# A change to a kernel

A Trainium2 kernel in raw Bass. Each change is traced through the code before it is run; then its result is given, and at the end why.

## The inputs

From the reference program:

~~~python
D_MODEL = 2048
BATCH = 1
SEQ = 256
DEPTH = 1
DEC_BATCH = 8
DEC_SEQ = 4
PAST_LEN = 2048
PAGE_SIZE = 128
D_MIX = D_MODEL
D_RG = D_MIX // 2
D_SC = D_MIX - D_RG
RG_HEADS = 16
RG_HEAD_DIM = D_RG // RG_HEADS
RG_CONV_W = 4
RG_C = 8.0
SC_GROUPS = 16
SC_CONV_W = 3
D_IN = 2 * D_RG + 3 * D_SC
N_MEM = 256
XA_HEADS = 4
XA_HEAD_DIM = D_MODEL // XA_HEADS
N_GROUPS = 4
EXPERTS_PER_GROUP = 4
N_EXPERTS = N_GROUPS * EXPERTS_PER_GROUP
TOP_K = 2
D_FF = D_MODEL // 4
EPS = 1e-6
kernel_name = "hymba_rglru_shortconv_memxattn_hmoe_step"
~~~

The reference program's inputs, by name, type and shape:

~~~text
x_prompt: float32 [1, 256, 2048]
x_sample: float32 [8, 4, 2048]
state_rglru_h: float32 [1, 8, 1024]
state_rglru_conv: float32 [1, 8, 3, 1024]
state_sconv: float32 [1, 8, 2, 1024]
cache_mem_k: float32 [1, 8, 256, 4, 512]
cache_mem_v: float32 [1, 8, 256, 4, 512]
mem_prompt: float32 [1, 256, 2048]
norm_mix: float32 [1, 2048]
w_in: float32 [1, 2048, 5120]
rg_conv_w: float32 [1, 4, 1024]
rg_conv_b: float32 [1, 1024]
rg_w_a: float32 [1, 16, 64, 64]
rg_b_a: float32 [1, 1024]
rg_w_x: float32 [1, 16, 64, 64]
rg_b_x: float32 [1, 1024]
rg_lambda: float32 [1, 1024]
sc_conv_w: float32 [1, 3, 1024]
norm_rg_out: float32 [1, 1024]
norm_sc_out: float32 [1, 1024]
w_out: float32 [1, 2048, 2048]
norm_xattn: float32 [1, 2048]
norm_mem: float32 [1, 2048]
xa_w_q: float32 [1, 2048, 2048]
xa_w_k: float32 [1, 2048, 2048]
xa_w_v: float32 [1, 2048, 2048]
xa_w_o: float32 [1, 2048, 2048]
norm_moe: float32 [1, 2048]
router_group_w: float32 [1, 2048, 4]
router_group_b: float32 [1, 4]
router_expert_w: float32 [1, 2048, 16]
router_expert_b: float32 [1, 16]
expert_w_gate: float32 [1, 16, 2048, 512]
expert_w_up: float32 [1, 16, 2048, 512]
expert_w_down: float32 [1, 16, 512, 2048]
norm_final: float32 [2048]
~~~

## The kernel

This version passes the check below. Parts that the changes do not touch are left out, as marked.

~~~python
import math
from contextlib import ExitStack
import numpy as np
import concourse.bass as bass
from concourse import mybir
ALU = mybir.AluOpType
# ... lines 7 to 12 stand in the diff
TP = 256
NB, ST = 8, 4
T = TP + NB * ST
RG = D // 2
GB = RG // P
CW, SW = 4, 3
NM = 256
NH = 4
# ... lines 21 to 26 stand in the diff
SCALE = 1.0 / math.sqrt(D // NH)
XP = TP + NB * (CW - 1 + ST) + CW - 1
XO = XP - (CW - 1)
UP = TP + NB * (SW - 1 + ST) + SW - 1
UO = UP - (SW - 1)
# ... lines 32 to 37 stand in the diff
               ("norm_rg_out", 1), ("norm_sc_out", 1), ("state_rglru_conv", NB * (CW - 1)),
               ("state_rglru_h", NB), ("state_sconv", NB * (SW - 1)), ("norm_final", 2)):
    ROWS[_n] = _r
    _r += _c
NROWS = _r
S_CONV, S_H, S_SC = 0, (1 + NB) * (CW - 1), (1 + NB) * CW
# ... lines 44 to 63 stand in the diff
    def __init__(self, sem):
        self.sem, self.n, self.i, self.per = sem, 0, None, 0
    def tick(self, ins, by=1):
        ins.then_inc(self.sem, by)
        self.n += by
        return ins
    def value(self, n=None):
        n = self.n if n is None else n
# ... lines 72 to 77 stand in the diff
        self.i = None
def build(nc, a, o):
    ctx = ExitStack()
    with ctx:
        def sb(name, shape, dt=F32):
            return ctx.enter_context(nc.sbuf_tensor(name, shape, dt))
        def sem(name):
            return ctx.enter_context(nc.semaphore(name))
        ring = sb("ring", [P, SLOTS, KT * TW])
        xT = sb("xT", [P, DB, T])
        hT = sb("hT", [P, DB, T])
        mT = sb("mT", [P, DB, NM])
        kv_stage = sb("kv_stage", [P, 2, 2, TW])
        vec = sb("vec", [P, GB, NROWS])
        ident = sb("ident", [P, P])
        mean_d = sb("mean_d", [P, P])
        mean_g = sb("mean_g", [P, P])
        ones = sb("ones", [P, P])
        rstd = sb("rstd", [P, 2, T])
        small = sb("small", [P, 8, GB])
        consts = sb("consts", [P, 8])
# ... lines 99 to 105 stand in the diff
            if len(shape) == 2:
                v = v.rearrange("p (a b) -> p a b", b=shape[1])
            if len(shape) == 3:
                v = v.rearrange("p (a b c) -> p a b c", b=shape[1], c=shape[2])
            return v, at + n
        x_nat, at = cut(0, 3, D)
        mem_nat, at = cut(at, 2, D)
        pack, at = cut(at, RG)
        mem_sq, at = cut(at, DB, NM)
        rgx, at = cut(0, GB, XP)
        gelu, at = cut(at, GB, T)
        scb, at = cut(at, GB, T)
        usc, at = cut(at, GB, UP)
        xc, at = cut(at, GB, XO)
        HG = GB // 2
        gr, at = cut(at, HG, XO)
        gi, at = cut(at, HG, XO)
        ge, at = cut(at, HG, XO)
        gE, at = cut(at, HG, XO)
        sq_mix, _ = cut(at - 4 * HG * XO, DB, T)
        uc, _ = cut(0, GB, UO)
        wbd = kv_stage[:, :, :, :].rearrange("p a b c -> p (a b c)").rearrange("p (a b c) -> p a b c", a=2, b=GB)
        oT = hT
        qT, at = cut(0, DB, T)
        kT, at = cut(at, DB, NM)
# ... lines 131 to 146 stand in the diff
        tile_used = sem("tile_used")
        unit_done = sem("unit_done")
        half_free = [sem("half0_free"), sem("half1_free")]
        x_loaded, mem_loaded, pack_loaded, wbd_loaded, wr_loaded = map(
            sem, ("x_loaded", "mem_loaded", "pack_loaded", "wbd_loaded", "wr_loaded"))
        consts_set, wbd_zeroed = sem("consts_set"), sem("wbd_zeroed")
        dve_step, act_step, pool_step = sem("dve_step"), sem("act_step"), sem("pool_step")
        squares_ready = sem("squares_ready")
        mem_sq_ready = sem("mem_sq_ready")
        h_ready = sem("h_ready")
        root_ready = sem("root_ready")
        m_ready, xc_ready, pads_ready = sem("m_ready"), sem("xc_ready"), sem("pads_ready")
        lam_in, lam_exp = sem("lam_in"), sem("lam_exp")
        clamp_ready, exp_ready, mult_in_ready, mult_ready, scanned = map(
            sem, ("clamp_ready", "exp_ready", "mult_in_ready", "mult_ready", "scanned"))
# ... lines 162 to 168 stand in the diff
        def gain(name, b):
            return vec[:, b % GB, ROWS[name] + b // GB:ROWS[name] + b // GB + 1]
        def plus(n, i, per):
            return n if i is None else n + i * per
        def start_unit(pe, u, i=None, per=0):
            if u >= 2:
                pe.wait_ge(half_free[u % 2], plus(2 * (u // 2), i, per))
        def read_out(eng, u, i=None, per=0):
            eng.wait_ge(half_free[u % 2], plus(2 * (u // 2) + 2, i, per))
        def after_event(eng, e, i=None, per=0):
            eng.wait_ge(unit_done, plus(e + 1, i, per))
        def after_tile(eng, t, i=None, per=0):
            eng.wait_ge(tile_used, plus(t + 1, i, per))
        def bank(u, b):
            return ps[:, 4 * (u % 2) + b, :]
        def half(u, n=T, banks=4):
            return ps[:, 4 * (u % 2):4 * (u % 2) + banks, 0:n]
# ... lines 186 to 189 left out
        def wait_tile(pe, t, i=None, per=8):
            pe.wait_ge(ring_loaded[t % SLOTS], plus(16 * (t // SLOTS + 1), i, 16 * per // SLOTS))
        def tile_of(t):
            return ring[:, t % SLOTS, :].rearrange("p (k n) -> p k n", k=KT)
# ... lines 194 to 197 left out
        w_in, w_out, w_q, w_k, w_v, w_o = (tiles_of(a[n][0]) for n in (
            "w_in", "w_out", "xa_w_q", "xa_w_k", "xa_w_v", "xa_w_o"))
        e_gate = a["expert_w_gate"][0].rearrange("e (g k p) f -> e g p k f", k=KT, p=P)
        e_up = a["expert_w_up"][0].rearrange("e (g k p) f -> e g p k f", k=KT, p=P)
        e_down = a["expert_w_down"][0].rearrange("e (k p) m -> e p k m", p=P)
# ... lines 203 to 206 left out
        def _(sp):
            sp.dma_start(x_nat[:, 0:2, :], a["x_prompt"][0].rearrange("(c p) d -> p c d", p=P)).then_inc(x_loaded, 16)
            sp.dma_start(x_nat[0:NB * ST, 2, :], a["x_sample"].rearrange("b t d -> (b t) d")).then_inc(x_loaded, 16)
            for name, rows in (("norm_mix", 2), ("norm_xattn", 2), ("norm_mem", 2), ("norm_moe", 2), ("rg_conv_w", CW),
# ... lines 211 to 213 left out
                src = a[name]
                if name == "norm_final":
                    src = src.rearrange("(r c) -> r c", c=RG)
                elif name.startswith("norm") and rows == 2:
                    src = src[0].rearrange("(r c) -> r c", c=RG)
                elif name in ("state_rglru_conv", "state_sconv"):
                    src = src[0].rearrange("b r c -> (b r) c")
                elif len(src.shape) == 3:
                    src = src[0]
# ... lines 223 to 225 left out
            for n, name in enumerate(("rg_w_a", "rg_w_x")):
                for e in range(2):
                    src = a[name][0].rearrange("(b two) i j -> two i b j", two=2)[e]
# ... lines 229 to 233 left out
            def load_tile(t, dst, src, i=None, per=8):
                if t >= SLOTS:
                    v = t - SLOTS + 1
                    sp.wait_ge(tile_used, v if i is None else v + i * per)
                sp.dma_start(dst, src).then_inc(ring_loaded[t % SLOTS], 16)
            def load_matrix(name, w, pairs):
# ... lines 240 to 242 left out
                first = 1 if name == "w_in" else 0
                with sp.Fori(first, pairs) as i:
                    for j in range(8):
                        t = TILE[name] + j
                        v = t - SLOTS + 1
                        sp.wait_ge(tile_used, v + i * 8)
# ... lines 249 to 255 left out
            with sp.Fori(0, NB // 2) as i:
                for j in range(8):
                    src = cache[(j // 2) % 2][bass.ds(i * 2 + j // 4, 1), j % 2].rearrange("o p f -> (o p) f")
                    load_tile(TILE["cache"] + j, ring[:, (TILE["cache"] + j) % SLOTS, :], src, i)
            sp.wait_ge(kv_stored[0], 16 * 4)
            sp.wait_ge(kv_stored[1], 16 * 4)
            for j in range(4):
# ... lines 263 to 277 stand in the diff
            nc.gpsimd.memset(ident[:, :], 0.0).then_inc(pool_step, 1)
            pool.wait_ge(pool_step, 1)
            nc.gpsimd.affine_select(out=ident[:, :], in_=ident[:, :], compare_op=ALU.not_equal, fill=1.0, base=0,
                                    pattern=[[-1, P]], channel_multiplier=1).then_inc(consts_set, 1)
            nc.gpsimd.memset(mean_d[:, :], 1.0 / D).then_inc(consts_set, 1)
            nc.gpsimd.memset(mean_g[:, :], 1.0 / RG).then_inc(consts_set, 1)
# ... lines 284 to 289 stand in the diff
                    pool.dma_start(mem_out[n][:, :, g * TW:(g + 1) * TW], kv_stage[:, g % 2, :, :]
                                   ).then_inc(kv_stored[g % 2], 16)
            read_out(pool, UNIT["states"])
            s = states_nat
            def out_rows(name, r0, n):
                dst = o[name][0]
                if len(dst.shape) == 3:
                    dst = dst.rearrange("b r c -> (b r) c")
                pool.dma_start(dst, s[r0:r0 + n, :]).then_inc(states_stored, 16)
            out_rows("p_conv", S_CONV, CW - 1)
            out_rows("s_conv", S_CONV + CW - 1, NB * (CW - 1))
            out_rows("p_h", S_H, 1)
# ... lines 302 to 316 stand in the diff
            def turn(u, src_of, rows, blocks=DB):
                start_unit(pe, u)
                for b in range(blocks):
                    t = nc.tensor.transpose(bank(u, b // 4)[:, b % 4 * P:b % 4 * P + rows], src_of(b),
                                            ident[0:rows, 0:rows])
                t.then_inc(unit_done, 1)
            pe.wait_ge(consts_set, 6)
            pe.wait_ge(x_loaded, 32)
            for c in range(3):
                rows = P if c < 2 else NB * ST
                turn(UNIT["x"] + c, lambda b: x_nat[0:rows, c, b * P:(b + 1) * P], rows)
            pe.wait_ge(mem_loaded, 16)
            for c in range(2):
# ... lines 330 to 337 stand in the diff
                m.then_inc(unit_done, 1)
            pe.wait_ge(squares_ready, 1)
            stat(UNIT["x_stat"], [(mean_d, hT, range(DB), T)])
            pe.wait_ge(mem_sq_ready, 2)
            stat(UNIT["mem_stat"], [(mean_d, mem_sq, range(DB), NM)])
            def project(name, pairs):
                with pe.Fori(0, pairs) as i:
                    for cg in range(2):
                        u = UNIT[name] + cg
                        start_unit(pe, u, i, 2)
                        for g in range(4):
# ... lines 349 to 354 left out
                            m.then_inc(tile_used, 1)
            pe.wait_ge(h_ready, 1)
# ... lines 357 to 359 left out
            for h in range(2):
                for n in range(2):
# ... lines 362 to 365 left out
                    m.then_inc(unit_done, 1)
# ... lines 367 to 450 left out
            m.then_inc(unit_done, 1)
# ... lines 452 to 454 left out
            for hf in range(2):
# ... lines 456 to 462 left out
                m.then_inc(*((tile_used, 2) if hf else (unit_done, 1)))
# ... lines 464 to 468 left out
            pe.wait_ge(h_ready, 4)
# ... lines 470 to 472 left out
            for c in range(3):
                rows = P if c < 2 else NB * ST
                for k in range(DB):
# ... lines 476 to 522 stand in the diff
                m.then_inc(unit_done, 1)
        @block.scalar
        def _(act):
            step = Count(act_step)
            fn, copy = nc.scalar.activation, nc.scalar.copy
            u = UNIT["x"] + 1
            after_event(act, EVENT["x"] + 1)
            copy(quads(xT[:, :, P:2 * P]), from_banks(u)).then_inc(half_free[u % 2], 2)
            for c in range(2):
                u = UNIT["mem"] + c
                after_event(act, EVENT["mem"] + c)
                copy(quads(mT[:, :, c * P:(c + 1) * P]), from_banks(u)).then_inc(half_free[u % 2], 2)
                read_out(act, u)
                fn(mem_sq[:, :, c * P:(c + 1) * P], mT[:, :, c * P:(c + 1) * P], ACT.Square).then_inc(mem_sq_ready, 1)
            u = UNIT["pack"]
            after_event(act, EVENT["pack"])
            copy(vec[:, :, :].rearrange("p (b k) n -> p b k n", k=4), from_banks(u, NROWS)[:, 0:2]
                 ).then_inc(half_free[u % 2], 2)
# ... lines 541 to 548 stand in the diff
            def to_padded(dst, u, g, lead):
                copy(dst[:, 4 * g:4 * g + 4, lead:lead + TP], half(u, TP)).then_inc(half_free[u % 2], 1)
                for b in range(4):
                    m = copy(sample_cols(dst[:, 4 * g + b, lead + TP:], lead, ST),
                             bank(u, b)[:, TP:T].rearrange("p (b t) -> p b t", t=ST))
                m.then_inc(half_free[u % 2], 1)
# ... lines 555 to 558 left out
            for g in range(2):
                u = UNIT["w_in"] + 2 + g
                after_tile(act, TILE["w_in"] + 4 * (2 + g) + 3)
                fn(gelu[:, 4 * g:4 * g + 4, :], half(u), ACT.Gelu_apprx_tanh).then_inc(half_free[u % 2], 2)
# ... lines 563 to 565 left out
            for h in range(2):
                if h:
                    act.wait_ge(scanned, 1)
                for n, (dst, bias) in enumerate(((gr, "rg_b_a"), (gi, "rg_b_x"))):
# ... lines 570 to 574 left out
                    m.then_inc(half_free[u % 2], 2)
# ... lines 576 to 593 left out
            copy(states_nat[0:NSTATE, :].rearrange("p (a b) -> p a b", a=2), half(u, 512, 2)[0:NSTATE]
                 ).then_inc(half_free[u % 2], 2)
            root("xattn_stat", rstd[:, 0, :], bank(UNIT["xattn_stat"], 0)[:, 0:T])
            for g in range(4):
                u = UNIT["w_q"] + g
                after_tile(act, TILE["w_q"] + 4 * g + 3)
                copy(qT[:, 4 * g:4 * g + 4, :], half(u)).then_inc(half_free[u % 2], 2)
            with act.Fori(0, NB // 2) as i:
                for s in range(2):
                    u = UNIT["sample"] + 5 * s
                    after_tile(act, TILE["cache"] + 4 * s, i, 8)
                    copy(quads(kT[:, :, 0:P]), from_banks(u)).then_inc(half_free[u % 2], 2)
                    act.wait_ge(max_ready, s + 1 + i * 2)
                    fn(pr[:, 0, :], bank(u + 2, 0)[:, 0:NM], ACT.Exp, bias=st[:, 1, 0:1], scale=SCALE,
                       accum_out=st[:, 2, 0:1]).then_inc(half_free[u % 2], 2)
            u = UNIT["prompt"]
            after_tile(act, TILE["prompt_kv"])
            copy(quads(kT[:, :, 0:P]), from_banks(u)).then_inc(half_free[u % 2], 2)
            act.wait_ge(max_ready, NB + 1)
            for n in range(2 * NH):
                m = fn(pr[:, n, :], bank(u + 2, n // 2)[:, n % 2 * NM:(n % 2 + 1) * NM], ACT.Exp,
                       bias=st[:, 1, n:n + 1], scale=SCALE, accum_out=st[:, 2, n:n + 1])
            m.then_inc(half_free[u % 2], 2)
            root("moe_stat", rstd[:, 0, :], bank(UNIT["moe_stat"], 0)[:, 0:T])
            act.wait_ge(gate_in, 1)
# ... lines 619 to 634 stand in the diff
        def _(dve):
            step = Count(dve_step)
            v = nc.vector
            tt, ts, stt = v.tensor_tensor, v.tensor_scalar, v.scalar_tensor_tensor
            def then(ins):
                step.tick(ins)
                dve.wait_ge(dve_step, step.value())
            for c, rows in ((0, P), (2, NB * ST)):
                u = UNIT["x"] + c
                after_event(dve, EVENT["x"] + c)
                v.tensor_copy(quads(xT[:, :, c * P:c * P + rows]), from_banks(u, rows)).then_inc(half_free[u % 2], 2)
            for c in range(3):
                read_out(dve, UNIT["x"] + c)
            tt(hT[:, :, :], xT[:, :, :], xT[:, :, :], ALU.mult).then_inc(squares_ready, 1)
# ... lines 649 to 658 stand in the diff
                if ready is not None:
                    m.then_inc(ready, 1)
            apply_norm("norm_mix", UNIT["x_stat"], xT, hT, range(DB), rstd[:, 0, :], T, h_ready)
            apply_norm("norm_mem", UNIT["mem_stat"], mT, mT, range(DB), rstd[:, 1, 0:NM], NM, m_ready)
# ... lines 663 to 726 left out
            for h in range(2):
                blocks = range(HG * h, HG * h + HG)
# ... lines 729 to 748 left out
                for b in range(HG):
                    r = ROWS["state_rglru_h"]
                    at = lambda x: x[:, b, TP:].rearrange("p (b t) -> p b t", t=CW - 1 + ST)[:, :, CW - 2:CW - 1]
# ... lines 752 to 815 left out
            after_tile(dve, TILE["prompt_kv"] + 1)
# ... lines 817 to 826 left out
            v.tensor_copy(pT[:, :, :].rearrange("p c n -> p (c n)").rearrange("p (b n) -> p b n", b=4), half(u + 3, 512)
                          ).then_inc(half_free[(u + 3) % 2], 2)
            for hf in range(2):
                if hf:
                    after_tile(dve, TILE["prompt_kv"] + 3)
                else:
                    after_event(dve, e + 2)
                v.tensor_copy(oT[:, 8 * hf:8 * hf + 8, 0:TP].rearrange("p (b two) n -> p b two n", two=2),
                              half(u + 4 + hf, 512).rearrange("p b (two n) -> p b two n", two=2)
                              ).then_inc(half_free[(u + 4 + hf) % 2], 2)
# ... lines 837 to 840 left out
            def first_max(x, top, onehot, tmp):
# ... lines 842 to 845 left out
                then(tt(onehot, tmp, over(G(15, 1), 4), ALU.is_equal))
            for n in range(4):
                v.memset(w4[:, n:n + 1], 4.0 - n)
            then(v.memset(lg[:, :, :], 0.0))
# ... lines 850 to 855 stand in the diff
            m.then_inc(half_free[u % 2], 2)
            read_out(dve, u)
            first_max(lg[:, :, 0:NG], G(0, 1), G(1), G(2))
            tt(G(3), lg[:, :, 0:NG], over(G(0, 1), 4), ALU.subtract).then_inc(gate_in, 1)
# ... lines 860 to 865 left out
                m = v.tensor_reduce(G(9)[:, c], by_expert[:, c].rearrange("p g j -> p j g"), AX.X, ALU.add)
            then(m)
            first_max(G(9), G(10, 1), G(11), G(2))
            then(stt(out=G(12), in0=G(11), scalar=-1e30, in1=G(9), op0=ALU.mult, op1=ALU.add))
# ... lines 870 to 875 stand in the diff
            then(tt(G(11), G(11), over(G(18, 1), 4), ALU.mult))
            then(tt(G(18, 1), G(18, 1), G(17, 1), ALU.mult))
            then(tt(G(14), G(14), over(G(18, 1), 4), ALU.mult))
            then(tt(G(11), G(11), G(14), ALU.add))
# ... lines 880 to 912 stand in the diff
        'rg_lambda', 'sc_conv_w', 'norm_rg_out', 'norm_sc_out', 'w_out', 'norm_xattn', 'norm_mem', 'xa_w_q',
        'xa_w_k', 'xa_w_v', 'xa_w_o', 'norm_moe', 'router_group_w', 'router_group_b', 'router_expert_w',
        'router_expert_b', 'expert_w_gate', 'expert_w_up', 'expert_w_down', 'norm_final']
_OUTS = [('y_prompt', (1, TP, D)), ('y_sample', (NB, ST, D)), ('p_h', (1, 1, RG)), ('p_conv', (1, 1, CW - 1, RG)),
# ... lines 917 to 934 left out
~~~

## The check

Each version is built for the chip and then run in the instruction-level simulator with its race detector on. The run must end, and the outputs must be finite and agree with the reference within bounds. A version can fail by a data race, a semaphore race, a deadlock, NaN or inf, wrong values, a read of memory that it has not written, or a refusal by the build. The simulator fills memory that was never written with NaN and refuses most reads of bytes that still belong to an earlier tile.

## Change 1, to the kernel above

~~~diff
--- before.py
+++ after.py
@@ -7,6 +7,8 @@
 ACT = mybir.ActivationFunctionType
 AX = mybir.AxisListType
 F32 = mybir.dt.float32
+F32R = mybir.dt.float32r
+I32 = mybir.dt.int32
 P = 128
 D = 2048
 DB = D // P
@@ -21,6 +23,7 @@
 HB = DB // NH
 NG, EG = 4, 4
 NE = NG * EG
+TOP_K = 2
 FF = D // 4
 EPS = 1e-6
 RG_C = 8.0
@@ -32,6 +35,9 @@
 SLOTS = 8
 TW = 512
 KT = 4
+C = 64
+NJ = 2 * -(-((TOP_K * T + NE * (C - 1)) // C) // 2)
+NOWHERE = 1000
 ROWS, _r = {}, 0
 for _n, _c in (("norm_mix", 2), ("norm_xattn", 2), ("norm_mem", 2), ("norm_moe", 2), ("rg_conv_w", CW),
                ("rg_conv_b", 1), ("rg_b_a", 1), ("rg_b_x", 1), ("rg_lambda", 1), ("sc_conv_w", SW),
@@ -44,20 +50,20 @@
 NSTATE = S_SC + (1 + NB) * (SW - 1)
 TILE, _t = {}, 0
 for _n, _c in (("w_in", 40), ("w_k", 16), ("w_v", 16), ("w_out", 16), ("w_q", 16), ("cache", 4 * NB),
-               ("prompt_kv", 4), ("w_o", 16), ("moe", 12 * NE)):
+               ("prompt_kv", 4), ("w_o", 16), ("moe", 24)):
     TILE[_n] = _t
     _t += _c
 UNIT, _u = {}, 0
 for _n, _c in (("x", 3), ("mem", 2), ("pack", 1), ("x_stat", 1), ("mem_stat", 1), ("w_in", 10), ("gates", 4),
                ("w_k", 4), ("w_v", 4), ("mix_stat", 1), ("states", 1), ("w_out", 4), ("xattn_stat", 1), ("w_q", 4),
-               ("sample", 5 * NB), ("prompt", 6), ("w_o", 4), ("moe_stat", 1), ("router", 1), ("gate_t", 1),
-               ("moe", 7 * NE), ("final_stat", 1), ("y", 3)):
+               ("sample", 5 * NB), ("prompt", 6), ("w_o", 4), ("moe_stat", 1), ("router", 1), ("h_tok", 3),
+               ("places", 1), ("moe", 2 + 2 * 8 - 2), ("final_stat", 1), ("y", 3)):
     UNIT[_n] = _u
     _u += _c
 EVENT, _e = {}, 0
 for _n, _c in (("x", 3), ("mem", 2), ("pack", 1), ("x_stat", 1), ("mem_stat", 1), ("gates", 4), ("mix_stat", 1),
                ("states", 1), ("xattn_stat", 1), ("sample", 2 * NB), ("prompt", 3), ("moe_stat", 1), ("router", 1),
-               ("gate_t", 1), ("moe", NE), ("final_stat", 1), ("y", 3)):
+               ("h_tok", 3), ("places", 1), ("moe", 1 + 2 * 5 - 1), ("final_stat", 1), ("y", 3)):
     EVENT[_n] = _e
     _e += _c
 class Count:
@@ -72,6 +78,9 @@
         return n if self.i is None else n + self.i * self.per
     def enter(self, i, per):
         self.i, self.per, self.start = i, per, self.n
+    def leave_dynamic(self, times):
+        assert self.n - self.start == self.per, (self.n - self.start, self.per)
+        self.n, self.i = self.start, times
     def leave(self, times):
         assert self.n - self.start == self.per, (self.n - self.start, self.per)
         self.n = self.start + times * self.per
@@ -99,7 +108,16 @@
         states = sb("states", [P, GB, NSTATE])
         wr = sb("wr", [P, DB, NG + NE])
         rbias = sb("rbias", [P, NG + NE])
-        A = sb("A", [P, 17100])
+        before = sb("before", [P, P])
+        place_iota = sb("place_iota", [P, C])
+        expert_of = sb("expert_of", [1, NJ], I32)
+        loops = sb("loops", [1, 1], I32)
+        with nc.sbuf_tensor("A", [P, 17472], F32) as A:
+            pass
+        h_tok = [sb(f"h_tok_{n}", [P, 3, D], F32R) for n in ("hi", "lo")]
+        pick = sb("pick", [P, 2, 3, C], F32R)
+        spread = sb("spread", [C, 2, T], F32R)
+        yr = [sb(f"y_{n}", [C, D], F32R) for n in ("hi", "lo")]
         def cut(at, *shape):
             n = math.prod(shape)
             v = A[:, at:at + n]
@@ -131,16 +149,27 @@
         pr, at = cut(at, 2 * NH, NM)
         pT, at = cut(at, 2, NH * TP)
         st, at = cut(at, 4, 2 * NH)
+        A_all, A = A, mT[:, :, :].rearrange("p a b -> p (a b)")
         lg, at = cut(0, 3, NG + NE)
         gt, at = cut(at, 3, 20 * 4)
         gate16, at = cut(at, 3, NE)
-        gateT, at = cut(at, T)
-        gmask, at = cut(at, T)
-        gbc, at = cut(at, T)
-        silu, at = cut(at, KT, T)
-        actT, at = cut(at, KT, T)
+        mask16, at = cut(at, 3, NE)
+        posm, at = cut(at, 3, NE)
         w4, at = cut(at, 4)
-        y_nat, at = cut(at, 3, D)
+        tab, at = cut(at, 6, NE)
+        cmp, at = cut(at, NJ, NE)
+        jt, at = cut(at, 6, NJ)
+        job_first = jt[:, 5, :]
+        shifted, at = cut(at, 2, 4)
+        job_gate, at = cut(at, 2, 4)
+        slot_gate, at = cut(at, 2, 4)
+        pick32, at = cut(at, 2, 3, C)
+        xe, at = cut(at, DB, C)
+        silu, at = cut(at, KT, C)
+        actT, at = cut(at, KT, C)
+        assert at <= DB * NM
+        A = A_all
+        y_nat = ring[:, 0:3, :]
         states_nat = kv_stage[:, :, :, :].rearrange("p a b c -> p (a b c)")[:, 0:RG]
         ps = ctx.enter_context(nc.psum_tensor("ps", [P, 8, 512], F32))
         ring_loaded = [sem(f"ring_loaded{s}") for s in range(SLOTS)]
@@ -162,7 +191,9 @@
         kv_stored = [sem("kv_stored0"), sem("kv_stored1")]
         states_ready, states_stored = sem("states_ready"), sem("states_stored")
         max_ready, probs_scaled = sem("max_ready"), sem("probs_scaled")
-        gate_in, gate_exp, gate_ready, gmask_ready = map(sem, ("gate_in", "gate_exp", "gate_ready", "gmask_ready"))
+        gate_in, gate_exp, mask_ready, jobs_ready = map(sem, ("gate_in", "gate_exp", "mask_ready", "jobs_ready"))
+        h_hi_ready, h_tok_ready, pick_ready, y_hi_ready = map(
+            sem, ("h_hi_ready", "h_tok_ready", "pick_ready", "y_hi_ready"))
         y_stored = sem("y_stored")
         def G(n, w=4):
             return gt[:, :, 4 * n:4 * n + w]
@@ -263,15 +294,33 @@
                 load_tile(TILE["prompt_kv"] + j, ring[:, (TILE["prompt_kv"] + j) % SLOTS, :],
                           mem_out[j // 2][:, j % 2, :])
             load_matrix("w_o", w_o, 2)
-            with sp.Fori(0, NE // 2) as i:
-                for j in range(24):
-                    e, part, g = j // 12, j % 12 // 4, j % 4
-                    pick = bass.ds(i * 2 + e, 1)
-                    if part < 2:
-                        src = (e_gate, e_up)[part][pick, g].rearrange("o p k f -> (o p) k f")
-                    else:
-                        src = e_down[pick, :, :, g * TW:(g + 1) * TW].rearrange("o p k f -> (o p) k f")
-                    load_tile(TILE["moe"] + j, tile_of(TILE["moe"] + j), src, i, per=24)
+            def expert_tile(e, j, t, i=None):
+                part, g = j // 4, j % 4
+                if part < 2:
+                    src = (e_gate, e_up)[part][bass.ds(e, 1), g].rearrange("o p k f -> (o p) k f")
+                else:
+                    src = e_down[bass.ds(e, 1), :, :, g * TW:(g + 1) * TW].rearrange("o p k f -> (o p) k f")
+                load_tile(t, tile_of(t), src, i, per=24)
+            for j in range(8):
+                expert_tile(0, j, TILE["moe"] + j)
+            sp.wait_ge(jobs_ready, 2)
+            def pair_of_jobs(i, last):
+                for n in range(2 if last else 3):
+                    e = sp.value_load(expert_of[0:1, bass.ds(i * 2 + n, 1)], min_val=0, max_val=NE - 1)
+                    for j in range(8 if n == 0 else 0, 8 if n == 2 else 12):
+                        expert_tile(e, j, TILE["moe"] + 12 * n + j, i)
+            n_loops = sp.value_load(loops[0:1, 0:1], min_val=NE // 2 - 1, max_val=NJ // 2 - 1)
+            with sp.Fori(0, n_loops) as i:
+                pair_of_jobs(i, False)
+            pair_of_jobs(n_loops, True)
+            for c in range(3):
+                read_out(sp, UNIT["y"] + c, n_loops, 16)
+                if c < 2:
+                    sp.dma_start(o["y_prompt"][0, c * P:(c + 1) * P, :], y_nat[:, c, :]).then_inc(y_stored, 16)
+                else:
+                    sp.dma_start(o["y_sample"].rearrange("b t d -> (b t) d"), y_nat[0:NB * ST, 2, :]
+                                 ).then_inc(y_stored, 16)
+            sp.wait_ge(y_stored, 16 * 3)
         @block.gpsimd
         def _(pool):
             nc.gpsimd.memset(wbd[:, :, :, :].rearrange("p a b c -> p (a b c)"), 0.0).then_inc(wbd_zeroed, 1)
@@ -284,6 +333,11 @@
             nc.gpsimd.memset(ones[:, :], 1.0).then_inc(consts_set, 1)
             nc.gpsimd.memset(consts[:, 0:1], EPS).then_inc(consts_set, 1)
             nc.gpsimd.memset(consts[:, 1:2], -0.5).then_inc(consts_set, 1)
+            pool.wait_ge(consts_set, 6)
+            nc.gpsimd.affine_select(out=before[:, :], in_=ones[:, :], compare_op=ALU.is_gt, fill=0.0, base=0,
+                                    pattern=[[1, P]], channel_multiplier=-1).then_inc(consts_set, 1)
+            nc.gpsimd.iota(place_iota[:, :], pattern=[[1, C]], base=0, channel_multiplier=0,
+                           allow_small_or_imprecise_dtypes=True).then_inc(consts_set, 1)
             for n, name in enumerate(("w_k", "w_v")):
                 for g in range(4):
                     read_out(pool, UNIT[name] + g)
@@ -302,15 +356,7 @@
             out_rows("s_h", S_H + 1, NB)
             out_rows("p_sc", S_SC, SW - 1)
             out_rows("s_sc", S_SC + SW - 1, NB * (SW - 1))
-            for c in range(3):
-                read_out(pool, UNIT["y"] + c)
-                if c < 2:
-                    pool.dma_start(o["y_prompt"][0, c * P:(c + 1) * P, :], y_nat[:, c, :]).then_inc(y_stored, 16)
-                else:
-                    pool.dma_start(o["y_sample"].rearrange("b t d -> (b t) d"), y_nat[0:NB * ST, 2, :]
-                                   ).then_inc(y_stored, 16)
             pool.wait_ge(states_stored, 16 * 6)
-            pool.wait_ge(y_stored, 16 * 3)
         @block.tensor
         def _(pe):
             mm = nc.tensor.matmul
@@ -330,8 +376,8 @@
                 turn(UNIT["mem"] + c, lambda b: mem_nat[:, c, b * P:(b + 1) * P], P)
             pe.wait_ge(pack_loaded, 16 * 16)
             turn(UNIT["pack"], lambda b: pack[0:NROWS, b * P:(b + 1) * P], NROWS, GB)
-            def stat(u, parts):
-                start_unit(pe, u)
+            def stat(u, parts, i=None, per=0):
+                start_unit(pe, u, i, per)
                 for b, (w, sq, blocks, n) in enumerate(parts):
                     for k in blocks:
                         m = mm(bank(u, b)[:, 0:n], w[:, :], sq[:, k, :], start=(k == blocks[0]), stop=(k == blocks[-1]))
@@ -476,47 +522,98 @@
                     m = mm(bank(u, c)[0:rows, 0:NG + NE], hT[:, k, c * P:c * P + rows], wr[:, k, :],
                            start=(k == 0), stop=(k == DB - 1))
             m.then_inc(unit_done, 1)
-            u = UNIT["gate_t"]
+            for c in range(3):
+                rows = P if c < 2 else NB * ST
+                u = UNIT["h_tok"] + c
+                start_unit(pe, u)
+                for b in range(DB):
+                    m = nc.tensor.transpose(bank(u, b // 4)[0:rows, b % 4 * P:(b % 4 + 1) * P],
+                                            hT[:, b, c * P:c * P + rows], ident[:, :])
+                m.then_inc(unit_done, 1)
+            u = UNIT["places"]
             start_unit(pe, u)
-            pe.wait_ge(gate_ready, 1)
-            for c in range(3):
-                rows = P if c < 2 else NB * ST
-                m = nc.tensor.transpose(bank(u, 0)[0:NE, c * P:c * P + rows], gate16[0:rows, c, :], ident[0:rows, 0:rows])
+            pe.wait_ge(consts_set, 8)
+            pe.wait_ge(mask_ready, 1)
+            for c in range(3):
+                for k in range(c + 1):
+                    mm(bank(u, c)[:, 0:NE], before[:, :] if k == c else ones[:, :], mask16[:, k, :],
+                       start=(k == 0), stop=(k == c))
+            for k in range(3):
+                m = mm(bank(u, 3)[:, 0:NE], ones[:, :], mask16[:, k, :], start=(k == 0), stop=(k == 2))
             m.then_inc(unit_done, 1)
-            with pe.Fori(0, NE // 2) as i:
-                for e in range(2):
-                    u, t = UNIT["moe"] + 7 * e, TILE["moe"] + 12 * e
-                    start_unit(pe, u, i, 14)
-                    pe.wait_ge(gmask_ready, e + 1 + i * 2)
-                    mm(bank(u, 0)[:, 0:T], ones[0:NE, :], gmask[0:NE, :], start=True, stop=True).then_inc(unit_done, 1)
-                    for part in range(2):
-                        v = u + 1 + part
-                        start_unit(pe, v, i, 14)
-                        for g in range(4):
-                            tt = t + 4 * part + g
-                            wait_tile(pe, tt, i, 24)
-                            for k in range(KT):
-                                for b in range(4):
-                                    m = mm(bank(v, b)[:, 0:T], tile_of(tt)[:, k, b * P:(b + 1) * P], hT[:, KT * g + k, :],
-                                           start=(g == 0 and k == 0), stop=(g == 3 and k == KT - 1))
-                            m.then_inc(tile_used, 1)
-                    read_out(pe, u + 2, i, 14)
+            def pick_unit(u, s, i, first=False):
+                start_unit(pe, u, i, 16)
+                if first:
+                    pe.wait_ge(pick_ready, 1)
+                else:
+                    pe.wait_ge(pick_ready, (2 if s else 3) + i * 2)
+                for b in range(DB):
+                    for c in range(3):
+                        for n in range(2):
+                            mm(bank(u, b // 8)[:, b % 8 * C:(b % 8 + 1) * C], h_tok[n][:, c, b * P:(b + 1) * P],
+                               pick[:, s, c, :], start=(c == 0 and n == 0), stop=(c == 2 and n == 1))
+                for c in range(3):
+                    mm(bank(u, 2)[0:C, 0:1], pick32[:, s, c, :], job_gate[:, s, c:c + 1], start=(c == 0), stop=(c == 2))
+                for c in range(3):
+                    rows = P if c < 2 else NB * ST
+                    m = nc.tensor.transpose(bank(u, 3)[0:C, c * P:c * P + rows], pick32[0:rows, s, c, :], ident[0:rows, 0:rows])
+                m.then_inc(unit_done, 1)
+            def branch_unit(u, t, i):
+                start_unit(pe, u, i, 16)
+                for g in range(4):
+                    wait_tile(pe, t + g, i, 24)
+                    for k in range(KT):
+                        for b in range(4):
+                            m = mm(bank(u, b)[:, 0:C], tile_of(t + g)[:, k, b * P:(b + 1) * P], xe[:, KT * g + k, :],
+                                   start=(g == 0 and k == 0), stop=(g == 3 and k == KT - 1))
+                    m.then_inc(tile_used, 1)
+            def pair(i, last):
+                for s in range(2):
+                    end = last and s == 1
+                    u, t = UNIT["moe"] + 2 + 8 * s, TILE["moe"] + 12 * s
+                    branch_unit(u, t + 4, i)
+                    if not end:
+                        pick_unit(u + 1, 1 - s, i)
+                    d = u + (1 if end else 2)
+                    start_unit(pe, d, i, 16)
+                    read_out(pe, u, i, 16)
                     for g in range(4):
-                        v, tt = u + 3 + g, t + 8 + g
-                        start_unit(pe, v, i, 14)
-                        wait_tile(pe, tt, i, 24)
+                        wait_tile(pe, t + 8 + g, i, 24)
+                        for k in range(KT):
+                            m = mm(bank(d, g)[0:C, :], actT[:, k, :], tile_of(t + 8 + g)[:, k, :],
+                                   start=(k == 0), stop=(k == KT - 1))
+                        m.then_inc(tile_used, 1)
+                    if not end:
+                        read_out(pe, u + 1, i, 16)
+                        branch_unit(u + 3, t + 12, i)
+                    q0 = d + (1 if end else 2)
+                    read_out(pe, d, i, 16)
+                    for q in range(4):
+                        start_unit(pe, q0 + q, i, 16)
                         for b in range(4):
-                            for k in range(KT):
-                                m = mm(bank(v, b)[:, 0:T], tile_of(tt)[:, k, b * P:(b + 1) * P], actT[:, k, :],
-                                       start=(k == 0), stop=(k == KT - 1))
-                        m.then_inc(tile_used, 1)
+                            k = 4 * q + b
+                            for n in range(2):
+                                m = mm(bank(q0 + q, b)[:, 0:T], yr[n][:, k * P:(k + 1) * P], spread[:, s, :],
+                                       start=(n == 0), stop=(n == 1))
+                        m.then_inc(unit_done, 1)
+            pe.wait_ge(h_tok_ready, 1)
+            read_out(pe, UNIT["h_tok"] + 1)
+            read_out(pe, UNIT["h_tok"] + 2)
+            pe.wait_ge(jobs_ready, 2)
+            n_loops = pe.value_load(loops[0:1, 0:1], min_val=NE // 2 - 1, max_val=NJ // 2 - 1)
+            pick_unit(UNIT["moe"], 0, None, first=True)
+            read_out(pe, UNIT["moe"])
+            branch_unit(UNIT["moe"] + 1, TILE["moe"], None)
+            with pe.Fori(0, n_loops) as i:
+                pair(i, False)
+            pair(n_loops, True)
             pe.wait_ge(squares_ready, 5)
-            stat(UNIT["final_stat"], [(mean_d, hT, range(DB), T)])
+            stat(UNIT["final_stat"], [(mean_d, hT, range(DB), T)], n_loops, 16)
             pe.wait_ge(h_ready, 5)
             for c in range(3):
                 rows = P if c < 2 else NB * ST
                 u = UNIT["y"] + c
-                start_unit(pe, u)
+                start_unit(pe, u, n_loops, 16)
                 for b in range(DB):
                     m = nc.tensor.transpose(bank(u, b // 4)[0:rows, b % 4 * P:(b % 4 + 1) * P],
                                             hT[:, b, c * P:c * P + rows], ident[:, :])
@@ -541,8 +638,8 @@
             act.wait_ge(lam_in, 1)
             fn(small[:, 1, :], small[:, 0, :], ACT.Exp, scale=-1.0)
             fn(consts[:, 2:3], consts[:, 1:2], ACT.Exp).then_inc(lam_exp, 1)
-            def root(name, dst, src):
-                after_event(act, EVENT[name])
+            def root(name, dst, src, i=None):
+                after_event(act, EVENT[name], i, 10)
                 fn(dst, src, ACT.Sqrt, bias=consts[:, 0:1]).then_inc(half_free[UNIT[name] % 2], 2)
             root("x_stat", rstd[:, 0, :], bank(UNIT["x_stat"], 0)[:, 0:T])
             root("mem_stat", rstd[:, 1, 0:NM], bank(UNIT["mem_stat"], 0)[:, 0:NM])
@@ -619,16 +716,44 @@
             fn(G(4), G(3), ACT.Exp).then_inc(gate_exp, 1)
             act.wait_ge(gate_in, 2)
             fn(G(17, 1), G(16, 1), ACT.Exp).then_inc(gate_exp, 1)
-            with act.Fori(0, NE // 2) as i:
-                for e in range(2):
-                    u = UNIT["moe"] + 7 * e + 1
-                    after_tile(act, TILE["moe"] + 12 * e + 3, i, 24)
-                    fn(silu[:, :, :], half(u), ACT.Silu).then_inc(half_free[u % 2], 2)
-            root("final_stat", rstd[:, 0, :], bank(UNIT["final_stat"], 0)[:, 0:T])
+            for c in range(3):
+                rows = P if c < 2 else NB * ST
+                after_event(act, EVENT["h_tok"] + c)
+                copy(h_tok[0][0:rows, c, :].rearrange("p (a b) -> p a b", a=4), half(UNIT["h_tok"] + c, 512)[0:rows]
+                     ).then_inc(h_hi_ready, 1)
+            act.wait_ge(jobs_ready, 2)
+            n_loops = act.value_load(loops[0:1, 0:1], min_val=NE // 2 - 1, max_val=NJ // 2 - 1)
+            def picked(u, s, i, e):
+                after_event(act, e, i, 10)
+                copy(slot_gate[0:C, s, 0:1], bank(u, 2)[0:C, 0:1])
+                copy(spread[:, s, :], bank(u, 3)[0:C, 0:T])
+                copy(xe[:, :, :].rearrange("p (a b) c -> p a b c", a=2),
+                     half(u, 512, 2).rearrange("p a (b c) -> p a b c", b=8)).then_inc(half_free[u % 2], 2)
+            def gate_branch(u, t, i):
+                after_tile(act, t + 3, i, 24)
+                fn(silu[:, :, :], half(u, C), ACT.Silu).then_inc(half_free[u % 2], 2)
+            def pair(i, last):
+                for s in range(2):
+                    end = last and s == 1
+                    u, t, e = UNIT["moe"] + 2 + 8 * s, TILE["moe"] + 12 * s, EVENT["moe"] + 1 + 5 * s
+                    if not end:
+                        picked(u + 1, 1 - s, i, e)
+                    d = u + (1 if end else 2)
+                    after_tile(act, t + 11, i, 24)
+                    fn(yr[0][:, :].rearrange("p (a b) -> p a b", a=4), half(d, 512)[0:C], ACT.Copy,
+                       scale=slot_gate[0:C, s, 0:1]).then_inc(y_hi_ready, 1)
+                    if not end:
+                        gate_branch(u + 3, t + 12, i)
+            picked(UNIT["moe"], 0, None, EVENT["moe"])
+            gate_branch(UNIT["moe"] + 1, TILE["moe"], None)
+            with act.Fori(0, n_loops) as i:
+                pair(i, False)
+            pair(n_loops, True)
+            root("final_stat", rstd[:, 0, :], bank(UNIT["final_stat"], 0)[:, 0:T], n_loops)
             for c in range(3):
                 rows = P if c < 2 else NB * ST
                 u = UNIT["y"] + c
-                after_event(act, EVENT["y"] + c)
+                after_event(act, EVENT["y"] + c, n_loops, 10)
                 copy(y_nat[0:rows, c, :].rearrange("p (a b) -> p a b", a=4), half(u, 512)[0:rows]
                      ).then_inc(half_free[u % 2], 2)
         @block.vector
@@ -649,10 +774,9 @@
             read_out(dve, UNIT["pack"])
             lam = vec[:, :, ROWS["rg_lambda"]]
             stt(out=small[:, 0, :], in0=lam, scalar=-1.0, in1=lam, op0=ALU.mult, op1=ALU.max).then_inc(lam_in, 1)
-            def apply_norm(name, u, src, dst, blocks, rs, n, ready=None):
-                if u is not None:
-                    read_out(dve, u)
-                    then(v.reciprocal(rs, rs))
+            def apply_norm(name, u, src, dst, blocks, rs, n, ready=None, i=None):
+                read_out(dve, u, i, 16)
+                then(v.reciprocal(rs, rs))
                 for b in blocks:
                     m = stt(out=dst[:, b, 0:n], in0=src[:, b, 0:n], scalar=gain(name, b % (2 * GB)), in1=rs,
                             op0=ALU.mult, op1=ALU.mult)
@@ -850,6 +974,10 @@
             dve.wait_ge(wr_loaded, 16 * 4)
             u = UNIT["router"]
             after_event(dve, EVENT["router"])
+            for n in range(2):
+                for r in (slice(NB * ST, 64), slice(64, P)):
+                    m = v.memset(h_tok[n][r, 2, :].bitcast(F32), 0.0)
+            m.then_inc(h_tok_ready, 1)
             for c in range(3):
                 rows = P if c < 2 else NB * ST
                 m = tt(lg[0:rows, c, :], bank(u, c)[0:rows, 0:NG + NE], rbias[0:rows, :], ALU.add)
@@ -870,6 +998,13 @@
             first_max(G(12), G(13, 1), G(14), G(2))
             tt(G(16, 1), G(13, 1), G(10, 1), ALU.subtract).then_inc(gate_in, 1)
             dve.wait_ge(gate_exp, 2)
+            then(tt(G(2), G(11), G(14), ALU.add))
+            for c in range(3):
+                m = tt(mask16[:, c, :].rearrange("p (g j) -> p g j", g=NG), G(1)[:, c].unsqueeze(2).broadcast_to([P, NG, EG]),
+                       G(2)[:, c].unsqueeze(1).broadcast_to([P, NG, EG]), ALU.mult)
+            then(m)
+            v.memset(mask16[NB * ST:64, 2, :], 0.0)
+            v.memset(mask16[64:P, 2, :], 0.0).then_inc(mask_ready, 1)
             then(v.tensor_reduce(G(18, 1), G(4), AX.X, ALU.add))
             then(stt(out=G(18, 1), in0=G(17, 1), scalar=1.0, in1=G(18, 1), op0=ALU.add, op1=ALU.mult))
             then(v.reciprocal(G(18, 1), G(18, 1)))
@@ -880,33 +1015,88 @@
             for c in range(3):
                 m = tt(gate16[:, c, :].rearrange("p (g j) -> p g j", g=NG), G(1)[:, c].unsqueeze(2).broadcast_to([P, NG, EG]),
                        G(11)[:, c].unsqueeze(1).broadcast_to([P, NG, EG]), ALU.mult)
-            m.then_inc(gate_ready, 1)
-            u = UNIT["gate_t"]
-            after_event(dve, EVENT["gate_t"])
-            v.tensor_copy(gateT[0:NE, :], bank(u, 0)[0:NE, 0:T]).then_inc(half_free[u % 2], 2)
+            then(m)
+            for c in range(3):
+                rows = P if c < 2 else NB * ST
+                u = UNIT["h_tok"] + c
+                dve.wait_ge(h_hi_ready, c + 1)
+                hi, lo = (h_tok[n][0:rows, c, :].rearrange("p (a b) -> p a b", a=4) for n in range(2))
+                tt(lo, half(u, 512)[0:rows], hi.bitcast(F32), ALU.subtract).then_inc(half_free[u % 2], 2)
+            u = UNIT["places"]
+            after_event(dve, EVENT["places"])
+            for c in range(3):
+                m = stt(out=posm[:, c, :], in0=bank(u, c)[:, 0:NE], scalar=4.0 * NOWHERE, in1=mask16[:, c, :],
+                        op0=ALU.add, op1=ALU.mult)
+            then(m)
+            v.tensor_copy(tab[:, 0, :], bank(u, 3)[:, 0:NE]).then_inc(half_free[u % 2], 2)
+            ts(posm[:, :, :], posm[:, :, :], -4.0 * NOWHERE, None, ALU.add)
             read_out(dve, u)
-            with dve.Fori(0, NE // 2) as i:
+            counts, jobs, ends, onesr = (tab[:, n, :] for n in range(4))
+            v.memset(onesr, 1.0)
+            then(ts(jobs, counts, float(C), 1.0, ALU.is_gt, ALU.add))
+            for n in range(2, -(-T // C)):
+                then(stt(out=jobs, in0=counts, scalar=float(C * n), in1=jobs, op0=ALU.is_gt, op1=ALU.add))
+            then(v.tensor_tensor_scan(ends, onesr, jobs, 0.0, ALU.mult, ALU.add))
+            dve.wait_ge(consts_set, 8)
+            iota_g = place_iota[:, 0:NJ]
+            over_e = ends.unsqueeze(1).broadcast_to([P, NJ, NE])
+            then(tt(cmp[:, :, :], over_e, iota_g.unsqueeze(2).broadcast_to([P, NJ, NE]), ALU.is_le))
+            then(v.tensor_reduce(jt[:, 0, :], cmp[:, :, :], AX.X, ALU.add))
+            then(tt(cmp[:, :, :], cmp[:, :, :], jobs.unsqueeze(1).broadcast_to([P, NJ, NE]), ALU.mult))
+            then(v.tensor_reduce(jt[:, 1, :], cmp[:, :, :], AX.X, ALU.add))
+            then(tt(jt[:, 2, :], iota_g, jt[:, 1, :], ALU.subtract))
+            then(ts(jt[:, 3, :], jt[:, 0, :], float(NE), float(NOWHERE), ALU.is_ge, ALU.mult))
+            then(stt(out=job_first, in0=jt[:, 2, :], scalar=float(C), in1=jt[:, 3, :], op0=ALU.mult, op1=ALU.add))
+            then(ts(jt[:, 0, :], jt[:, 0, :], float(NE - 1), None, ALU.min))
+            v.tensor_copy(expert_of[0:1, :], jt[0:1, 0, :]).then_inc(jobs_ready, 1)
+            then(ts(jt[:, 2, 0:NJ // 2], iota_g[:, 0:NJ // 2], 2.0, ends[:, NE - 1:NE], ALU.mult, ALU.is_lt))
+            then(v.tensor_reduce(jt[:, 4, 0:1], jt[:, 2, 1:NJ // 2], AX.X, ALU.add))
+            v.tensor_copy(loops[0:1, 0:1], jt[0:1, 4, 0:1]).then_inc(jobs_ready, 1)
+            dve.wait_ge(jobs_ready, 2)
+            n_loops = dve.value_load(loops[0:1, 0:1], min_val=NE // 2 - 1, max_val=NJ // 2 - 1)
+            def make_picks(s, g):
+                if isinstance(g, int):
+                    e, first = 0, job_first[:, 0:1]
+                    cols = lambda x: x[:, :, 0]
+                else:
+                    e = dve.value_load(expert_of[0:1, bass.ds(g, 1)], min_val=0, max_val=NE - 1)
+                    first = job_first[:, bass.ds(g, 1)]
+                    cols = lambda x: x[:, :, bass.ds(e, 1)].rearrange("p c o -> p (c o)")
+                v.tensor_copy(job_gate[:, s, 0:3], cols(gate16))
+                then(ts(shifted[:, s, 0:3], cols(posm), first, None, ALU.subtract))
+                for c in range(3):
+                    ts(pick32[:, s, c, :], place_iota[:, :], shifted[:, s, c:c + 1], None, ALU.is_equal)
+                    m = ts(pick[:, s, c, :], place_iota[:, :], shifted[:, s, c:c + 1], None, ALU.is_equal)
+                m.then_inc(pick_ready, 1)
+            def pair(i, last):
+                for s in range(2):
+                    end = last and s == 1
+                    u, t, e = UNIT["moe"] + 2 + 8 * s, TILE["moe"] + 12 * s, EVENT["moe"] + 1 + 5 * s
+                    if not end:
+                        make_picks(1 - s, i * 2 + (s + 1))
+                    after_tile(dve, t + 7, i, 24)
+                    read_out(dve, u - 1, i, 16)
+                    tt(actT[:, :, :], silu[:, :, :], half(u, C), ALU.mult).then_inc(half_free[u % 2], 2)
+                    d = u + (1 if end else 2)
+                    dve.wait_ge(y_hi_ready, s + 1 + i * 2)
+                    stt(out=yr[1][:, :].rearrange("p (a b) -> p a b", a=4), in0=half(d, 512)[0:C],
+                        scalar=slot_gate[0:C, s, 0:1], in1=yr[0][:, :].bitcast(F32).rearrange("p (a b) -> p a b", a=4),
+                        op0=ALU.mult, op1=ALU.subtract).then_inc(half_free[d % 2], 2)
+                    q0 = d + (1 if end else 2)
+                    for q in range(4):
+                        after_event(dve, e + (0 if end else 1) + q, i, 10)
+                        x = xT[:, 4 * q:4 * q + 4, :]
+                        tt(x, x, half(q0 + q), ALU.add).then_inc(half_free[(q0 + q) % 2], 2)
+            make_picks(0, 0)
+            with dve.Fori(0, n_loops) as i:
                 step.enter(i, 2)
-                for e in range(2):
-                    u, t = UNIT["moe"] + 7 * e, TILE["moe"] + 12 * e
-                    ts(gmask[0:NE, :], gateT[0:NE, :], ident[0:NE, bass.ds(i * 2 + e, 1)], None, ALU.mult
-                       ).then_inc(gmask_ready, 1)
-                    after_event(dve, EVENT["moe"] + e, i, 2)
-                    v.tensor_copy(gbc[:, :], bank(u, 0)[:, 0:T]).then_inc(half_free[u % 2], 2)
-                    read_out(dve, u, i, 14)
-                    read_out(dve, u + 1, i, 14)
-                    then(tt(silu[:, :, :], silu[:, :, :], gbc.unsqueeze(1).broadcast_to([P, KT, T]), ALU.mult))
-                    after_tile(dve, t + 7, i, 24)
-                    tt(actT[:, :, :], silu[:, :, :], half(u + 2), ALU.mult).then_inc(half_free[(u + 2) % 2], 2)
-                    for g in range(4):
-                        after_tile(dve, t + 8 + g, i, 24)
-                        x = xT[:, 4 * g:4 * g + 4, :]
-                        tt(x, x, half(u + 3 + g), ALU.add).then_inc(half_free[(u + 3 + g) % 2], 2)
-                step.leave(NE // 2)
-            for g in range(2):
-                read_out(dve, UNIT["moe"] + 7 * NE - 2 + g)
+                pair(i, False)
+            step.leave_dynamic(n_loops)
+            pair(n_loops, True)
+            for q in range(4):
+                read_out(dve, UNIT["final_stat"] - 4 + q, n_loops, 16)
             tt(hT[:, :, :], xT[:, :, :], xT[:, :, :], ALU.mult).then_inc(squares_ready, 1)
-            apply_norm("norm_final", UNIT["final_stat"], xT, hT, range(DB), rstd[:, 0, :], T, h_ready)
+            apply_norm("norm_final", UNIT["final_stat"], xT, hT, range(DB), rstd[:, 0, :], T, h_ready, n_loops)
     return nc
 _INS = ['x_prompt', 'x_sample', 'state_rglru_h', 'state_rglru_conv', 'state_sconv', 'cache_mem_k', 'cache_mem_v',
         'mem_prompt', 'norm_mix', 'w_in', 'rg_conv_w', 'rg_conv_b', 'rg_w_a', 'rg_b_a', 'rg_w_x', 'rg_b_x',
~~~

### Trace

**1. Hunks in order.**
- Constants: `C=64`, `NJ` = 2·ceil(24/2) = 24, new TILE, UNIT and EVENT lengths, `leave_dynamic`.
- Buffers: A becomes 17472 floats and is released at once. `h_tok`, `pick`, `spread` and `yr` are allocated after it. Router and expert scratch moves into mT, and `y_nat` into ring slots 0 to 2.
- Semaphores: `mask_ready`, `jobs_ready`, `h_hi_ready`, `h_tok_ready`, `pick_ready`, `y_hi_ready`.
- SP: expert tiles are chosen by a loaded register, and SP takes over the y stores. Pool: `before` and `place_iota`; its y stores go.
- PE, ACT, DVE: token-major h, places, pick/gate/up/down/scatter jobs with a dynamic trip count, and offset final waits.

**2. Space.** Per partition in bytes: ring 65536, xT and hT 36864, mT 16384, kv_stage 8192, vec 8·71·4 = 2272, four 128-wide squares 2048, rstd 2304, small and consts 288, states 1728, wr and rbias 1360, the new small four 868, A 69888. The sum is 207732 of about 212,800. The later group is 49152+1536+2304+16384 = 69376, which fits in the bytes A gave back, since leaving the context frees them. The mT scratch ends at float 3016 of 4096. The largest printed cut of A ends at 17064.

**3. Does the overlay on A collide with live data?** The first write is `v.memset(h_tok[n][r, 2, :]...)` after the router event. PE has by then issued and completed every attention matmul in program order, and those waited on ACT and DVE for pr and pT. The printed A names are dead there. mT was last read by the memory projections. Row slices start at 32 (32 rows) and 64 (64 rows), and the bytes that the copies skip are the ones zeroed. No overlap is left.

**4. consts_set.** Pool makes six increments, waits for 6, then makes two more. Waits of 6 and 8 therefore each have one meaning. `before[p,i]` is 1 for i > p, so the places matmul counts earlier tokens. Its lhsT is `ones` for whole earlier chunks.

**5. Start-up deadlock?** Units are router 92, h_tok 93 to 95, places 96, moe 97. Unit 95 needs 93 freed by DVE's `tt(lo, ...)`, which needs `h_hi_ready` 1. ACT gives that after `gate_in` 1 and 2, and DVE posts both before it. DVE never waits for places until it has freed all three. Places needs 94 and `mask_ready`, both earlier on DVE. The chain moves.

**6. Job table.** Jobs per expert are max(1, ceil(count/64)); the thresholds are 64, 128, 192 and 256, and counts reach at most 288. Extra jobs beyond 16 sum to at most floor((576−k)/64), which is at most 8, so at most 24 jobs. `loops` counts j in 1..11 with 2j < total, giving ceil(N/2)−1, from 7 to 11, which matches the stated bounds. Job 0 is always expert 0, as SP's early `expert_tile(0, ...)` assumes. For odd N the spare job has expert clipped to 15 and first at least 1000, so nothing matches and its contribution is zero. Padding rows have mask 0 and posm −4000. Their gates may be nonzero but are finite and never picked.

**7. Units.** Each job half uses u (up), u+1 (pick), u+2 (down), u+3 (next gate), u+4 to u+7 (scatter). Start-up uses 2, each iteration 16, the last pair 8+6 = 14. The total is 16+16n, the table has 16, and the offset is 16 per trip (8 units per half, 2 each). final_stat is 113+16n. Up is freed by DVE, pick by ACT, down by DVE after `y_hi_ready`, gate by ACT, scatter by DVE: two each.

**8. Events.** One pick, then 10 per trip, then 9 gives 10+10n; the table has 10. With `end`, no pick exists and DVE uses `e + 0 + q`. Agreement holds.

**9. Tiles.** SP preloads 0..7. Trip i loads 8..11, 12..23, 24..31, and the last call loads 8..23. PE consumes up t+4, down t+8, next gate t+12, in that order. Trip 0 gives 4..27, trip 1 gives 28..51, and the last 4..23 plus 24n. Ring waits advance 16·24/8 = 48 per trip. The highest expert index read is 2n+1, at most 23.

**10. Is `read_out(dve, u - 1, i, 16)` the wrong unit?** For s=1 unit u−1 is moe+9, the last scatter, while the gate is moe+5. Both lie in one half. `start_unit` admits moe+9 only after moe+5 and moe+7 were freed, so the threshold covers ACT's silu. DVE itself issued the moe+9 increment earlier, so there is no self-deadlock. The name is odd but the count suffices.

**11. Reuse between jobs.**
- pick: waits are 1 for job 0, then 2+2i and 3+2i. make_picks overwrites buffer 1−s only after DVE waited on tiles and scatter later than its last pick unit.
- xe: PE issues up before the next pick, ACT rewrites after that pick's event, and the next gate waits `read_out(pe, u + 1, ...)`.
- silu: the next gate is behind `read_out(pe, u, ...)` for actT, so ACT cannot overtake DVE.
- yr: ACT waits tile t+11 of the next half, which follows the previous scatter on PE. DVE follows ACT's `y_hi_ready`.
- spread and slot_gate: ACT refills after a pick event, which follows the scatter and down read-out of that buffer's former job. ACT's own read of slot_gate follows PE's read-out of the pick, so the same-engine read has a semaphore chain, as the Trainium skill requires for such reads.
- xT: successive adds to one block are separated by half_free through PE.

**12. PSUM.** Each pick column block starts and stops before the next one in its bank, so clearing bits, which the Trainium skill says spares data, harms nothing. Bank columns are 8·64 = 512, 1, and 288. ACT and DVE meet on `d` only in order.

**13. Operands.** One PSUM input per VectorE instruction; two SBUF tensor inputs start in quadrant 0. Scatter has K=64 and N=288. hi plus lo restores nearly full fp32, since the selectors are 0 or 1 and `yr[1]` takes the residue. Whether the builder takes fp32r bytes zeroed through a bitcast, or a Copy with a pointer scale, the Trainium skill does not say; nothing printed contradicts them.

**14. Step counter.** make_picks(0, 0) ticks before `enter(i, 2)`; each trip ticks twice. `leave_dynamic` keeps n at start and adds 2·n_loops, so the final pair and norm wait on true values.

**15. Removed branch.** apply_norm lost its `u is not None` case. The printed callers pass a unit; other callers are left out.

**16. End.** The y event follows all scatter and all tile reads, so ACT may overwrite ring slots 0 to 2. SP reads each after `read_out(sp, ...)` and waits for 48.

**17. Weighing.** No printed line gives a race, wrong count or bad value. The riskiest new access is DVE's silu read for s=1, closed by the same-half count in `read_out(dve, u - 1, i, 16)`. Remaining doubt lies with builder rules on fp32r and the unseen norm callers. The forecast is a pass.

Verdict before the run: it passes the check (chance of passing: 77 in 100).

### Result

The version passed the check.

## Why change 1 passed

A near version was refused by the build:

~~~text
AssertionError: Memset output 0 (h_tok_hi) accesses 96 partitions starting at partition 32; an SBUF/PSUM operand of a non-DMA instruction must start at partition 0 (up to 128 partitions), 64 (up to 64) or 32 or 96 (up to 32)
  line 1122, in kernel: build(nc, a, o)
  line 761, in build: @block.vector
  line 980, in _: m = v.memset(h_tok[n][NB * ST:P, 2, :].bitcast(F32), 0.0)
~~~

From that version to this one:

~~~diff
--- before.py
+++ after.py
@@ -314,4 +314,12 @@
                 pair_of_jobs(i, False)
             pair_of_jobs(n_loops, True)
+            for c in range(3):
+                read_out(sp, UNIT["y"] + c, n_loops, 16)
+                if c < 2:
+                    sp.dma_start(o["y_prompt"][0, c * P:(c + 1) * P, :], y_nat[:, c, :]).then_inc(y_stored, 16)
+                else:
+                    sp.dma_start(o["y_sample"].rearrange("b t d -> (b t) d"), y_nat[0:NB * ST, 2, :]
+                                 ).then_inc(y_stored, 16)
+            sp.wait_ge(y_stored, 16 * 3)
         @block.gpsimd
         def _(pool):
@@ -349,15 +357,5 @@
             out_rows("p_sc", S_SC, SW - 1)
             out_rows("s_sc", S_SC + SW - 1, NB * (SW - 1))
-            pool.wait_ge(jobs_ready, 2)
-            n_loops = pool.value_load(loops[0:1, 0:1], min_val=NE // 2 - 1, max_val=NJ // 2 - 1)
-            for c in range(3):
-                read_out(pool, UNIT["y"] + c, n_loops, 16)
-                if c < 2:
-                    pool.dma_start(o["y_prompt"][0, c * P:(c + 1) * P, :], y_nat[:, c, :]).then_inc(y_stored, 16)
-                else:
-                    pool.dma_start(o["y_sample"].rearrange("b t d -> (b t) d"), y_nat[0:NB * ST, 2, :]
-                                   ).then_inc(y_stored, 16)
             pool.wait_ge(states_stored, 16 * 6)
-            pool.wait_ge(y_stored, 16 * 3)
         @block.tensor
         def _(pe):
@@ -978,5 +976,6 @@
             after_event(dve, EVENT["router"])
             for n in range(2):
-                m = v.memset(h_tok[n][NB * ST:P, 2, :].bitcast(F32), 0.0)
+                for r in (slice(NB * ST, 64), slice(64, P)):
+                    m = v.memset(h_tok[n][r, 2, :].bitcast(F32), 0.0)
             m.then_inc(h_tok_ready, 1)
             for c in range(3):
@@ -1005,5 +1004,6 @@
                        G(2)[:, c].unsqueeze(1).broadcast_to([P, NG, EG]), ALU.mult)
             then(m)
-            v.memset(mask16[NB * ST:P, 2, :], 0.0).then_inc(mask_ready, 1)
+            v.memset(mask16[NB * ST:64, 2, :], 0.0)
+            v.memset(mask16[64:P, 2, :], 0.0).then_inc(mask_ready, 1)
             then(v.tensor_reduce(G(18, 1), G(4), AX.X, ALU.add))
             then(stt(out=G(18, 1), in0=G(17, 1), scalar=1.0, in1=G(18, 1), op0=ALU.add, op1=ALU.mult))
~~~

The easiest place to break was zeroing rows 32 to 127 of the third token chunk. The sample chunk holds only `NB * ST` = 32 rows, while `pick_unit` contracts `h_tok[n][:, c, ...]` and the places unit contracts `mask16[:, k, :]` over all 128 partitions. The 96 spare rows must therefore be cleared, and they begin at partition 32.

The deciding rule is stated by the build's message: a non-DMA operand starting at partition 32 may span up to 32 partitions, and one starting at 64 up to 64.

This version keeps to it with `for r in (slice(NB * ST, 64), slice(64, P)):`, giving 32 rows from 32 and 64 rows from 64. `mask16` is split in the same way.

The near version wrote `h_tok[n][NB * ST:P, 2, :]`, which is 96 partitions from 32, and was refused there. Its `mask16[NB * ST:P, 2, :]` also spans 96 partitions from 32. The message names only `h_tok_hi`, so a second refusal for `mask16` is likely but not run.

The diff also moves the y stores from Pool to SP; the message does not name them, and whether that move was needed is not run. In both places the increment sits on the last memset of the series. What a chip would do with the 96-partition form is not run.

The trace in hindsight. Step 3 decided it. It records "32 (32 rows) and 64 (64 rows)" and that the bytes the copies skip are the ones zeroed, but it states no start-partition rule and leaves the `mask16` split unmentioned. Step 17 ranked the `u - 1` wait as riskiest instead; that wait does hold.

The counts recompute: 207732 bytes, 69376 for the later group, 3016 floats of scratch, 24 jobs, 16 units and 10 events.

The result settles for this check step 13's doubts, the fp32r bytes zeroed through a bitcast and the Copy with a pointer scale, and step 15's unseen `apply_norm` callers. Step 15 rested on left-out lines; so did step 3 in part, for the last readers of mT.

To carry over. When a change clears the unused partitions of a partly filled tile, check each memset's start partition and row count against the build's limits: 128 from 0, 64 from 64, 32 from 32 or 96. Rows 32 to 127, cleared on their own without rows 0 to 31, need two memset instructions.
